# A change to a kernel

A Trainium2 kernel in raw Bass. Each change is traced through the code before it is run; then its result is given, and at the end why.

## The inputs

From the reference program:

~~~python
D_MODEL = 1024
BATCH = 1
SEQ = 1024
DEPTH = 2
DEC_BATCH = 8
DEC_SEQ = 8
PAST_LEN = 256
PAGE_SIZE = 128
MI_HEADS = 4
MI_DQK = 64
MI_DV = 128
MI_CHUNK = 64
GD_HEADS = 4
GD_DK = 128
GD_DV = 128
GD_CONV = 4
GD_CHUNK = 64
NSA_HEADS = 8
NSA_KV_HEADS = 2
HEAD_DIM = 64
CMP_BLOCK = 32
CMP_STRIDE = CMP_BLOCK // 2
CMP_HIDDEN = 256
SEL_BLOCK = 64
SEL_TOPN = 16
WINDOW = 512
FORCE_SCORE = 1e4
FOX_HEADS = 8
Q_BLOCK = 128
N_BUCKETS = 32
MAX_DISTANCE = 128
D_FF = 4 * D_MODEL
EPS = 1e-6
NEG_BIG = -1e30
N_EVEN = (DEPTH + 1) // 2
N_ODD = DEPTH // 2
MI_QKW = MI_HEADS * MI_DQK
MI_VW = MI_HEADS * MI_DV
GD_KW = GD_HEADS * GD_DK
GD_VW = GD_HEADS * GD_DV
GD_CONV_CH = 2 * GD_KW + GD_VW
EVEN_SPLITS = (MI_QKW, MI_QKW, MI_VW, MI_VW, MI_HEADS, MI_HEADS,
               GD_KW, GD_KW, GD_VW, GD_VW, GD_HEADS, GD_HEADS)
EVEN_MIX = MI_VW + GD_VW
NSA_KVW = NSA_KV_HEADS * HEAD_DIM
ODD_MIX = (NSA_HEADS + FOX_HEADS) * HEAD_DIM
kernel_name = 'hybrid_mlstm_gdn_nsa_fox_step'
~~~

The reference program's inputs, by name, type and shape:

~~~text
x_prompt: float32 [1, 1024, 1024]
x_sample: float32 [8, 8, 1024]
state_mlstm_c: float32 [1, 8, 4, 64, 128]
state_mlstm_n: float32 [1, 8, 4, 64]
state_mlstm_m: float32 [1, 8, 4]
state_gdn_s: float32 [1, 8, 4, 128, 128]
state_gdn_conv: float32 [1, 8, 3, 1536]
cache_nsa_kv: float32 [1, 20, 128, 4, 2, 64]
state_nsa_win: float32 [1, 8, 256, 2, 2, 64]
cache_fox_kv: float32 [1, 20, 128, 2, 8, 64]
cache_fox_logf: float32 [1, 20, 128, 8]
page_table: int32 [8, 2]
norm_mix: float32 [2, 1024]
norm_mlp: float32 [2, 1024]
norm_final: float32 [1024]
w_up: float32 [2, 1024, 4096]
w_down: float32 [2, 4096, 1024]
w_in_even: float32 [1, 1024, 3600]
w_out_even: float32 [1, 1024, 1024]
mi_b_i: float32 [1, 4]
mi_b_f: float32 [1, 4]
mi_norm: float32 [1, 512]
gd_conv_w: float32 [1, 4, 1536]
gd_a_log: float32 [1, 4]
gd_dt_bias: float32 [1, 4]
gd_norm: float32 [1, 128]
w_in_odd: float32 [1, 1024, 2848]
w_out_odd: float32 [1, 1024, 1024]
nsa_cmp_pos: float32 [1, 2, 32, 64]
nsa_cmp_w1: float32 [1, 2, 2048, 256]
nsa_cmp_w2: float32 [1, 2, 256, 64]
fox_b_f: float32 [1, 8]
rel_bias: float32 [32, 8]
~~~

## The kernel

This version passes the check below. Parts that the changes do not touch are left out, as marked.

~~~python
from contextlib import ExitStack, contextmanager
import numpy as np
import concourse.bass as bass
from concourse import mybir
F32 = mybir.dt.float32
F32R = mybir.dt.float32r
I32 = mybir.dt.int32
ALU = mybir.AluOpType
ACT = mybir.ActivationFunctionType
AX = mybir.AxisListType.X
P = 128
DM = 1024
KT = DM // P
NPROMPT = 1024
NB, NT = 8, 8
NS = NB * NT
TOK = NPROMPT + NS
CH = 364
TP = 3 * CH
NC = NPROMPT // P
# ... lines 21 to 31 left out
        self.sem, self.values, self.count, self.first = handle, values, 0, not values
        self.seen = {}
    def mark(self, name, by=1):
        assert name not in self.seen, name
        self.count += by
        self.seen[name] = self.count
        return by
# ... lines 39 to 79 left out
def r32(ap):
    return bass.AP(tensor=ROUNDED[ap.tensor.name], offset=ap.offset, ap=ap.ap)
# ... lines 82 to 87 left out
def first_split(nc, pool, s, W, n=1):
    raw, half, one = W["raw"], W["half"], W["ones"][:].unsqueeze(1).to_broadcast([P, KT, P])
    pool.wait_ge(s["first_raw"], 16 * n)
    nc.gpsimd.tensor_tensor(r32(half[0][:, 0]), raw[:, 0], one, ALU.mult).then_inc(s["first_high"], 1)
    pool.wait_ge(s["first_high"], n)
    nc.gpsimd.tensor_tensor(r32(half[1][:, 0]), raw[:, 0], r32(half[0][:, 0]), ALU.subtract).then_inc(s["first_low"], 1)
    pool.wait_ge(s["first_low"], n)
def stream(pr, name, ps, W, tiles, following=None, arrive=(), leave=(), norm=None, store=None, halves=(), first=False):
    nc = pr.nc
    total = len(tiles)
    raw, half, one = W["raw"], W["half"], W["ones"][:].unsqueeze(1).to_broadcast([P, KT, P])
    with pr.stage(name, steps=["pe", "act", "dve"], sems=["w0", "w1", "high", "split", "arrive", "leave", "stored", "raw0", "raw1"] + (FIRST if following else [])) as (block, s):
        pe_, act_, dve_ = s["pe"], s["act"], s["dve"]
# ... lines 101 to 107 stand in the diff
        def _(sp):
            def put(n):
                if store and n in store:
                    need(sp, tiles[n]["steps"][0][0], (n, 0))
# ... lines 112 to 138 left out
        def _(pool):
            pool.sem_inc(s["split"], 1)
            for g in range(1, total):
# ... lines 142 to 144 left out
                nc.gpsimd.tensor_tensor(r32(half[0][:, g % 2]), raw[:, g % 2], one, ALU.mult).then_inc(s["high"], 1)
                pool.wait_ge(s["high"], g)
                nc.gpsimd.tensor_tensor(r32(half[1][:, g % 2]), raw[:, g % 2], r32(half[0][:, g % 2]), ALU.subtract) \
# ... lines 148 to 150 left out
                first_split(nc, pool, s, W)
        @block.tensor
        def _(pe):
            def token_sums(squares):
# ... lines 155 to 160 stand in the diff
                pe.wait_ge(s["split"], n + 1)
                if n >= 2:
                    j = tiles[n - 2].get("release", len(tiles[n - 2]["steps"]) - 1)
                    need(pe, tiles[n - 2]["steps"][j][0], (n - 2, j))
                for k in range(KT):
# ... lines 166 to 170 left out
                    for a, b in HALVES:
                        if halves and n == 0 and (a, b) == (1, 0):
                            need(pe, "act", ("half_high", k))
                        if halves and n == 0 and (a, b) == (0, 1):
                            need(pe, "dve", ("half_low", k))
# ... lines 176 to 189 stand in the diff
            for n, t in enumerate(tiles):
                for j, (eng, f, *after) in enumerate(t["steps"]):
                    if eng != who:
# ... lines 193 to 201 left out
                    f(E, view[n % 2]).then_inc(on[who].sem, on[who].mark((n, j)))
        @block.scalar
        def _(act):
            def first_high(x):
                if first:
                    act.wait_ge(s[f"raw{x}"], 16)
                    nc.scalar.activation(r32(half[0][:, 0, 4 * x:4 * x + 4]), raw[:, 0, 4 * x:4 * x + 4], ACT.Copy) \
# ... lines 209 to 212 left out
            if norm:
# ... lines 214 to 217 left out
                nc.scalar.activation(norm["row"][:, 0:NPROMPT], row8, ACT.Copy).then_inc(act_.sem, act_.mark("row8"))
                nc.scalar.activation(norm["row"][:, NPROMPT:TP], row_end, ACT.Copy).then_inc(act_.sem, act_.mark("row"))
            for k, (x, hi, lo) in enumerate(halves):
                nc.scalar.activation(r32(hi), x, ACT.Copy).then_inc(act_.sem, act_.mark(("half_high", k)))
                if k in (1, 2):
                    first_high(k - 1)
            steps_of("act", act, nc.scalar)
# ... lines 225 to 230 stand in the diff
                    out, x, g, hi = norm["lows"][k]
                    V.scalar_tensor_tensor(out=r32(out), in0=x, scalar=g, in1=r32(hi), op0=ALU.mult, op1=ALU.subtract) \
                        .then_inc(dve_.sem, dve_.mark(("norm_low", k)))
                lows = list(range(len(norm["lows"])))
                if norm["total"] is not None:
                    V.memset(r, 1.0).then_inc(dve_.sem, dve_.mark("r"))
                    for k in lows[0:2]:
                        low(k)
# ... lines 239 to 241 left out
                    for k in lows[2:4]:
                        low(k)
# ... lines 244 to 249 left out
                for k in lows:
                    low(k)
            def first_low(x):
                if first:
                    need(dve, "act", ("first_high", x))
                    V.tensor_tensor(r32(half[1][:, 0, 4 * x:4 * x + 4]), raw[:, 0, 4 * x:4 * x + 4], r32(half[0][:, 0, 4 * x:4 * x + 4]), ALU.subtract) \
# ... lines 256 to 262 left out
                if k in (1, 2):
                    first_low(k - 1)
            if arrive:
                dve.wait_ge(s["arrive"], 16 * len(arrive))
# ... lines 267 to 278 stand in the diff
    hist_in, wrow = state[0:24, 0:1536], state[0:4, 1536:3072]
    with ExitStack() as c:
        with pr.stage("loadx", steps=["pe", "act", "dve", "pool"], sems=["x0", "x1", "pad", "state", "ident", "gains", "ones"] + FIRST) as (block, s):
            pe_, act_, dve_, pool_ = s["pe"], s["act"], s["dve"], s["pool"]
            def wide(i):
                return slice(P * i, P * i + (P if i < NC else TP - NPROMPT))
            def turned(i, j):
                return bank(ps, 2 * (i % 4) + j).rearrange("p (k t) -> p k t", k=4)[:, :, 0:token_rows(i)]
            @block.sync
            def _(sp):
                for i in range(NC + 1):
# ... lines 290 to 294 left out
                    sp.dma_start(xin[0:token_rows(i), i % 2, :], src).then_inc(s[f"x{i % 2}"], 16)
# ... lines 296 to 307 left out
            def _(pe):
                for i in range(NC + 1):
                    r = token_rows(i)
# ... lines 311 to 333 left out
            def _(pool):
                nc.gpsimd.memset(plain[:, :, TOK:TP], 0.0).then_inc(s["pad"], 1)
                pool.wait_ge(s["pad"], 1)
                for i in range(NC + 1):
                    pool.wait_ge(act_.sem, act_.at(("high", i, 0)))
                    nc.gpsimd.tensor_tensor(r32(xT[:, 0:4, wide(i)]), xT[:, 0:4, wide(i)], r32(hn[:, 0:4, wide(i)]), ALU.subtract) \
                        .then_inc(pool_.sem, pool_.mark(("low", i)))
                    pool.wait_ge(pool_.sem, pool_.at(("low", i)))
# ... lines 342 to 344 left out
            def _(act):
                def step(name, ins):
                    ins.then_inc(act_.sem, act_.mark(name))
                for i in range(NC + 1):
                    r = token_rows(i)
# ... lines 350 to 357 left out
                    for j in (0, 1):
                        act.wait_ge(dve_.sem, dve_.at(("scaled", i, j)))
                        w = slice(4 * j, 4 * j + 4)
                        step(("high", i, j), nc.scalar.activation(r32(hn[:, w, wide(i)]), xT[:, w, wide(i)], ACT.Copy))
# ... lines 362 to 364 left out
            def _(dve):
                V = nc.vector
                def step(name, ins):
                    ins.then_inc(dve_.sem, dve_.mark(name))
                step("ones", V.memset(rstd, float(DM)))
                step("pad", V.memset(xT[:, :, TOK:TP], 0.0))
# ... lines 371 to 376 left out
                def lower(i):
                    dve.wait_ge(act_.sem, act_.at(("high", i, 1)))
                    step(("low", i), V.tensor_tensor(r32(xT[:, 4:8, wide(i)]), xT[:, 4:8, wide(i)], r32(hn[:, 4:8, wide(i)]), ALU.subtract))
                for i in range(NC + 1):
                    r = token_rows(i)
# ... lines 382 to 397 left out
def mlstm(pr, I, O, C, Z, GC, RT, G, gam, blocks, bufs, ps):
# ... lines 399 to 411 left out
    batches = (slice(0, 5), slice(5, 7), slice(7, 9))
# ... lines 413 to 420 left out
    def cols(i):
        return slice(P * i, P * i + token_rows(i))
    def wide(i):
        return slice(P * i, P * i + (P if i < NC else TP - NPROMPT))
    def hp(h):
        return slice(64 * (h % 2), 64 * (h % 2) + 64)
# ... lines 427 to 434 left out
    with pr.stage("mlstm", steps=["pe", "act", "dve", "pool"], sems=["sel", "masks", "later", "state", "blocks", "gam", "gate", "st"]) as (block, s):
        pe_, act_, dve_, pool_ = s["pe"], s["act"], s["dve"], s["pool"]
        @block.sync
        def _(sp):
# ... lines 439 to 442 left out
            for x in range(2):
                sl = slice(64 * x, 64 * x + 64)
# ... lines 445 to 455 left out
            for x in range(2):
                sl = slice(64 * x, 64 * x + 64)
# ... lines 458 to 463 left out
            for x in range(2):
                sl = slice(64 * x, 64 * x + 64)
# ... lines 466 to 471 left out
        def _(pe):
            def need(st, name):
                pe.wait_ge(st.sem, st.at(name))
            def done(m, name):
                m.then_inc(pe_.sem, pe_.mark(name))
            for i in range(NC + 1):
                m = pe.transpose(ps[0:token_rows(i), 512 * 5 + P * i:512 * 5 + P * i + P], RT[:, cols(i)], C["ident"][:])
            done(m, "cols")
            pe.wait_ge(s["sel"], 16)
            for y in (0, 1):
                for x in (0, 1):
                    row = C["sel"][:, 4 + 2 * y + x, 0:64]
                    pe.matmul(bank(ps, 4)[hp(x), 16 * y:16 * y + NC], row, RT[:, P - 1:NPROMPT:P], start=True, stop=True)
                    m = pe.matmul(bank(ps, 4)[hp(x), 16 * y + 8:16 * y + 8 + NB], row, RT[:, NPROMPT + NT - 1:TOK:NT], start=True, stop=True)
            done(m, "ends")
            def prepare(i):
                k, r, cc = order.index(i), token_rows(i), cols(i)
# ... lines 489 to 509 left out
            def read_out(i):
                k, r = order.index(i), token_rows(i)
# ... lines 512 to 548 left out
            def turn_back(k):
                i = order[k]
                r = token_rows(i)
# ... lines 552 to 578 left out
        def _(act):
            A = nc.scalar
            def need(st, name):
                act.wait_ge(st.sem, st.at(name))
            def step(name, ins):
                ins.then_inc(act_.sem, act_.mark(name))
            def prepare(i):
                k, r = order.index(i), token_rows(i)
# ... lines 587 to 599 left out
            def squares(i):
                k, r = order.index(i), token_rows(i)
# ... lines 602 to 632 left out
        def _(pool):
            E = nc.gpsimd
            def need(st, name):
                pool.wait_ge(st.sem, st.at(name))
            def step(name, ins):
                ins.then_inc(pool_.sem, pool_.mark(name))
                pool.wait_ge(pool_.sem, pool_.at(name))
# ... lines 640 to 655 left out
            for k in range(NC + 1):
                w = wide(order[k])
                need(act_, ("high", k))
                step(("low", k), E.tensor_tensor(r32(Z[:, 4:8, w]), Z[:, 4:8, w], r32(Z[:, 0:4, w]), ALU.subtract))
        @block.vector
        def _(dve):
            V = nc.vector
            def step(name, ins):
                ins.then_inc(dve_.sem, dve_.mark(name))
            def need(st, name):
                dve.wait_ge(st.sem, st.at(name))
# ... lines 667 to 677 left out
            def decay(i):
                r, mask = token_rows(i), C["maskS"] if i == NC else C["maskP"]
# ... lines 680 to 687 left out
            def weights(i):
                r = token_rows(i)
# ... lines 690 to 715 left out
            def out(i):
                k, r = order.index(i), token_rows(i)
# ... lines 718 to 741 left out
            def scaled(k):
                r = token_rows(order[k])
# ... lines 744 to 747 left out
            def gated(k):
                i = order[k]
                r = token_rows(i)
# ... lines 751 to 788 left out
def deltanet(pr, I, O, C, Z, GC, RT, beta_rows, G, gam, W, following, bufs, ps):
# ... lines 790 to 808 left out
    U, V, VT = (early([P, 32, 32]) for n in range(3))
# ... lines 810 to 817 left out
    mm = late([P, 2, 2, 4, P])
# ... lines 819 to 823 left out
    def half(n, x):
        return bank(ps, n)[:, 256 * x:256 * x + 256].rearrange("p (h t) -> p h t", h=4)
    GB, TK, TV, KKT, QKT = (b4(n) for n in range(5))
    T1s, Xs, XTs, WTs, VNTs, Os, VNs = half(5, 0), half(5, 1), half(6, 0), half(6, 1), half(7, 0), half(7, 1), b4(5)
# ... lines 828 to 832 left out
    def cols(i):
        return slice(P * i, P * i + token_rows(i))
    def wide(i):
        return slice(P * i, P * i + (P if i < NC else TP - NPROMPT))
# ... lines 837 to 844 left out
    with pr.stage("delta", steps=["pe", "act", "dve", "pool"], sems=["state", "beta", "low", "lower", "inverse"] + [f"x{i}" for i in range(NC)] + ["out", "last", "gate0", "gate1"] + FIRST) as (block, s):
        pe_, act_, dve_, pool_ = s["pe"], s["act"], s["dve"], s["pool"]
        @block.sync
        def _(sp):
            sp.dma_start(beta, beta_rows[:, 0:NPROMPT].rearrange("h (c t) -> h c t", t=32)).then_inc(s["beta"], 16)
            sp.dma_start(Sb, I["state_gdn_s"][0].rearrange("b h k v -> k (b h) v")).then_inc(s["state"], 16)
            for i in range(NC):
                sp.wait_ge(dve_.sem, dve_.at(("mt", i)))
                for b in range(4):
                    w = slice(32 * b, 32 * b + 32)
                    sp.dma_start(LOW[:, i, w, :].rearrange("h p t -> p h t"), mt[w, i, :, w]).then_inc(s["low"], 16)
            sp.wait_ge(s["low"], 16 * 4 * NC)
# ... lines 857 to 870 left out
            for k in range(NC + 1):
# ... lines 872 to 877 left out
                sp.dma_start(gate[:, k % 2, :, 0:token_rows(i)], G[4:8, :, cols(i)].rearrange("h p t -> p h t")).then_inc(s[f"gate{k % 2}"], 16)
            sp.wait_ge(s["last"], 16)
        @block.tensor
        def _(pe):
            def need(st, name):
                pe.wait_ge(st.sem, st.at(name))
            def done(mm_, name):
                mm_.then_inc(pe_.sem, pe_.mark(name))
            def prepare(i):
                r, cc, k = token_rows(i), cols(i), order.index(i)
# ... lines 888 to 926 left out
            def sample_rest():
# ... lines 928 to 931 left out
                for h in hs:
                    m = pe.matmul(VNTs[:, h], bvs[0:r8, h], xts[0:r8, h], start=True, stop=False)
                    for b in range(NB):
                        w = slice(NT * b, NT * (b + 1))
# ... lines 936 to 944 left out
                for h in hs:
                    m = pe.matmul(Os[:, h], vns[0:r8, h], ats[0:r8, h], start=True, stop=False)
                    for b in range(NB):
                        w = slice(NT * b, NT * (b + 1))
# ... lines 949 to 1007 left out
            def turn_back(k):
                r = token_rows(order[k])
# ... lines 1010 to 1057 left out
        def _(act):
            A = nc.scalar
            def need(st, name):
                act.wait_ge(st.sem, st.at(name))
            def step(name, ins):
                ins.then_inc(act_.sem, act_.mark(name))
            def prepare(i):
                r, k = token_rows(i), order.index(i)
# ... lines 1066 to 1105 left out
            def root(k):
                i = order[k]
                r = token_rows(i)
# ... lines 1109 to 1137 left out
        def _(pool):
            G_ = nc.gpsimd
            def need(st, name):
                pool.wait_ge(st.sem, st.at(name))
            def step(name, ins):
                ins.then_inc(pool_.sem, pool_.mark(name))
                pool.wait_ge(pool_.sem, pool_.at(name))
            def decayed(i):
                need(act_, ("eg", i))
                need(pe_, ("KQ", i))
                r = token_rows(i)
# ... lines 1149 to 1176 left out
            def low(k):
                w = wide(order[k])
                need(act_, ("high", k))
                step(("low", k), G_.tensor_tensor(r32(Z[:, 16:20, w]), Z[:, 16:20, w], r32(Z[:, 8:12, w]), ALU.subtract))
            parts(0)
            for i in range(1, NC):
# ... lines 1183 to 1195 left out
                if i >= 3:
                    low(i - 3)
            for k in range(NC - 3, NC + 1):
                low(k)
        @block.vector
        def _(dve):
            V_ = nc.vector
            def step(name, ins):
                ins.then_inc(dve_.sem, dve_.mark(name))
            def need(st, name):
                dve.wait_ge(st.sem, st.at(name))
# ... lines 1207 to 1213 left out
            def prepare(i):
                r, D = token_rows(i), dtile(i)
# ... lines 1216 to 1273 left out
            def scaled(k):
                i = order[k]
                r = token_rows(i)
# ... lines 1277 to 1284 left out
            def gated(k):
# ... lines 1286 to 1288 left out
                r = token_rows(i)
# ... lines 1290 to 1320 left out
def layer0_products(pr, I, O, C, hn, low, Z, zg, GC, RT, row, rstd, W, conv_state, gate_tile, G, beta_rows, saved, room, ps):
# ... lines 1322 to 1328 left out
    quarter = [slice(32 * q, 32 * q + 4) for q in range(4)]
# ... lines 1330 to 1335 left out
    units = [gate_tile[:, CH * n:CH * (n + 1)] for n in range(3)]
# ... lines 1337 to 1354 left out
    raw, half, one = W["raw"], W["half"], W["ones"][:].unsqueeze(1).to_broadcast([P, KT, P])
    with pr.stage("products", steps=["pe", "act", "dve", "pool"],
                  sems=["w0", "w1", "high", "split", "small", "keep", "saved", "beta", "st", "G0", "G1"]) as (block, s):
        pe_, act_, dve_, pool_ = s["pe"], s["act"], s["dve"], s["pool"]
# ... lines 1359 to 1365 stand in the diff
            sp.wait_ge(pool_.sem, pool_.at("gate_zero"))
            for q, c0 in enumerate([1536, 1540, 3592, 3596]):
                sp.dma_start(raw[:, 1, :, 32 * q:32 * q + 4], w[:, c0:c0 + 4].rearrange("(k p) m -> p k m", p=P),
                             allow_slow_non_contiguous=True).then_inc(s["w1"], 16)
# ... lines 1370 to 1408 left out
        def _(pool):
            G_ = nc.gpsimd
            def step(name, ins):
                ins.then_inc(pool_.sem, pool_.mark(name))
                pool.wait_ge(pool_.sem, pool_.at(name))
# ... lines 1414 to 1417 left out
            for g in range(1, total):
# ... lines 1419 to 1421 left out
                G_.tensor_tensor(r32(half[0][:, g % 2]), raw[:, g % 2], one, ALU.mult).then_inc(s["high"], 1)
                pool.wait_ge(s["high"], g)
                G_.tensor_tensor(r32(half[1][:, g % 2]), raw[:, g % 2], r32(half[0][:, g % 2]), ALU.subtract).then_inc(s["split"], 1)
        @block.tensor
        def _(pe):
            claimed = []
            def need(st, name):
                pe.wait_ge(st.sem, st.at(name))
            def claim(what):
# ... lines 1431 to 1435 left out
                return view[what]
            def product(g):
                acc = claim(("product", g))
                pe.wait_ge(s["split"], g + 1)
# ... lines 1440 to 1446 stand in the diff
                need(act_, ("sq", j))
                for c in range(3):
                    mm = pe.matmul(unit_sums[32 * c:32 * c + 8], sumsel[:, j, :], sq[j % 2][:, CH * c:CH * (c + 1)], start=(j == 0), stop=(j == 7))
                mm.then_inc(pe_.sem, pe_.mark(("sums", j)))
            def turn(q):
                if q:
                    need(dve_, ("GC", q - 1))
                for i in range(4 * q, min(4 * q + 4, NC + 1)):
                    r = token_rows(i)
# ... lines 1456 to 1463 left out
            def spread(j):
                acc = claim(("spread", j))
                for x in (1, 2):
                    for c in range(3):
# ... lines 1468 to 1479 stand in the diff
                    need(dve_, "no_sums")
                    sums(0)
                if 4 <= g <= 10:
# ... lines 1483 to 1497 left out
        def _(act):
            A = nc.scalar
            def step(name, ins):
                ins.then_inc(act_.sem, act_.mark(name))
            def need(st, name):
                act.wait_ge(st.sem, st.at(name))
            need(pe_, "row")
            step("row8", A.activation(row[:, 0:NPROMPT], row8, ACT.Copy))
            step("row", A.activation(row[:, NPROMPT:TP], row_end, ACT.Copy))
# ... lines 1507 to 1551 left out
        @block.vector
        def _(dve):
            V = nc.vector
            def step(name, ins):
# ... lines 1556 to 1561 stand in the diff
                z, b = Z[:, 8 + j, :], j % 2
                ys = y[b][:, NPROMPT:TOK].rearrange("p (b t) -> p b t", t=NT)
                zs = z[:, NPROMPT:TOK].rearrange("p (b t) -> p b t", t=NT)
                step(("xs0", j), V.tensor_copy(xs[:, b, :, 0:3], hist[:, j, :].rearrange("p (b t) -> p b t", t=3)))
# ... lines 1566 to 1597 left out
            def gates_5():
                step("m_p", V.tensor_tensor_scan(R["m"][:, 0:NPROMPT], R["lf"][:, 0:NPROMPT], R["li"][:, 0:NPROMPT], 0.0, ALU.add, ALU.max))
                for b in range(NB):
                    w_ = slice(NPROMPT + NT * b, NPROMPT + NT * (b + 1))
                    step(("m_s", b), V.tensor_tensor_scan(R["m"][:, w_], R["lf"][:, w_], R["li"][:, w_], m0[:, b:b + 1], ALU.add, ALU.max))
                step("m_pad", V.memset(R["m"][:, TOK:TP], 0.0))
# ... lines 1604 to 1607 left out
                step("mp2", V.tensor_copy(R["mp"][:, NPROMPT:TOK].rearrange("h (b t) -> h b t", t=NT),
                                          m0.rearrange("h (b o) -> h b o", o=1).broadcast_to([4, NB, NT])))
            def gates_6():
# ... lines 1611 to 1617 left out
                step("m_out", V.tensor_copy(mout[:, 1:1 + NB], R["m"][:, NPROMPT + NT - 1:TOK:NT]))
# ... lines 1619 to 1624 left out
            for g in range(total):
                what = ("product", g)
                need(pe_, what)
                acc = view[what]
                if g == 0:
                    need(act_, "row")
                if g == 1:
                    step(("free", what), V.tensor_tensor(v3(zg[:]), acc, v3(row[:]), ALU.mult))
# ... lines 1633 to 1637 left out
                elif g in gate_of:
# ... lines 1639 to 1641 left out
                    step(("free", what), V.tensor_tensor(v3(gt[n % 2]), acc, v3(row[:]), ALU.mult))
                else:
# ... lines 1644 to 1650 left out
                    if mlstm_of.get(g) in (2, 3):
                        step(("free", what), V.scalar_tensor_tensor(out=v3(dst), in0=acc, scalar=0.125, in1=v3(row[:]), op0=ALU.mult, op1=ALU.mult))
                    else:
                        step(("free", what), V.tensor_tensor(v3(dst), acc, v3(row[:]), ALU.mult))
# ... lines 1655 to 1688 left out
                if g in mlstm_of:
# ... lines 1690 to 1692 left out
                    step(("free", what), V.tensor_tensor(v3(Z[:, 8 + j, :]), v3(Z[:, 8 + j, :]), view[what], ALU.mult))
def residual_tiles(ws, x, xT, first, total=None, squares=None, high=None, low=None, gcols=None, rounded=True, need={}):
    tiles = []
    for n in range(8):
        def add(e, acc, n=n):
            return e.tensor_tensor(v3(xT[:, n, :]), v3(xT[:, n, :]), acc, ALU.add)
        def square(e, acc, n=n):
            return e.activation(squares(n) if n else total, xT[:, n, :], ACT.Square)
        def scaled(e, acc, n=n):
            dst = high[:, n, :]
            return e.activation(r32(dst) if rounded else dst, xT[:, n, :], ACT.Copy, scale=gcols[:, n:n + 1])
        def sum_up(e, acc, n=n):
            return e.tensor_tensor(total, total, squares(n), ALU.add)
        def lower(e, acc, n=n):
            return e.scalar_tensor_tensor(out=r32(low[:, n, :]), in0=xT[:, n, :], scalar=gcols[:, n:n + 1], in1=r32(high[:, n, :]),
# ... lines 1708 to 1710 left out
        if total is not None:
# ... lines 1712 to 1715 left out
            if low is not None:
# ... lines 1717 to 1719 left out
def mlp(I, layer, xT, x, u, row, **ending):
    wu, wd = I["w_up"][layer], I["w_down"][layer]
    tiles = []
    for i in range(DFF // DM):
        for n in range(8):
            def scaled(e, acc, n=n):
                return e.tensor_tensor(v3(u[1][:, n, :]), acc, v3(row), ALU.mult)
            def square(e, acc, n=n):
                return e.scalar_tensor_tensor(out=u[1][:, n, :], in0=u[1][:, n, :], scalar=0.0, in1=u[1][:, n, :], op0=ALU.max, op1=ALU.mult)
            def high(e, acc, n=n):
                return e.activation(r32(u[0][:, n, :]), u[1][:, n, :], ACT.Copy)
            def low(e, acc, n=n):
                return e.tensor_tensor(r32(u[1][:, n, :]), u[1][:, n, :], r32(u[0][:, n, :]), ALU.subtract)
            tiles.append(dict(w=wu[:, i * DM + P * n:i * DM + P * (n + 1)], x=x, release=0,
                              steps=[("dve", scaled), ("dve", square), ("act", high), ("dve", low)]))
# ... lines 1735 to 1744 left out
def layer0(pr, I, O, Cc, xT, hn, wslots, row, rstd, gcols, ps):
    nc = pr.nc
    flat = xT[:].rearrange("p k t -> p (k t)")
    half = [wslots[:, 0:2], wslots[:, 2:4]]
# ... lines 1749 to 1752 left out
    with ExitStack() as c:
# ... lines 1754 to 1758 left out
        with ExitStack() as c2:
            W = {"raw": c2.enter_context(nc.sbuf_tensor("raw0", [P, 2, KT, P], F32)), "half": half, "ones": Cc["ones"]}
# ... lines 1761 to 1765 left out
            load_x(pr, I, xT, hn, Z[:, 12:20, :], zflat[:, 5 * TP:5 * TP + 2 * DM].rearrange("p (a d) -> p a d", a=2), Z[:, 4, 0:DM], zflat, hist, wcol, identr[:],
                   gcols, rstd, Cc, ps, (W, [dict(w=w[:, 1544:1544 + P])]))
            layer0_products(pr, I, O, Cc, hn, xT, Z, zg, GC, RT, row, rstd, W, (hist, wcol), gate_tile, G, beta_rows, saved, small, ps)
        wflat, hflat = wslots[:].rearrange("p a k m -> p (a k m)"), hn[:].rearrange("p k t -> p (k t)")
        last = residual_tiles(lambda n: I["w_out_even"][0][:, P * n:P * (n + 1)],
                              (Tiles(Z, [0, 1, 2, 3, 8, 9, 10, 11]), Tiles(Z, [4, 5, 6, 7, 16, 17, 18, 19])), xT, 0,
                              total=row[:], squares=lambda n: zg[:], high=hn, gcols=gcols[:, 1])
        with ExitStack() as c2:
# ... lines 1774 to 1779 left out
            W0 = {"raw": RT[:, 0:KT * P].rearrange("p (a k m) -> p a k m", a=1, k=KT), "half": half, "ones": Cc["ones"]}
            deltanet(pr, I, O, C, Z, GC, RT, beta_rows, G, gam, W0, last, [flat, hflat, wflat, row[:], zg[:], more[:]], ps)
        with ExitStack() as c2:
            W = {"raw": c2.enter_context(nc.sbuf_tensor("raw1", [P, 2, KT, P], F32)), "half": half, "ones": Cc["ones"]}
# ... lines 1784 to 1795 left out
def panel_split(nc, pool, sem, done, panel, n, x):
# ... lines 1797 to 1800 left out
    hi, lo = (h[:, 4 * x:4 * x + 4] for h in panel["half"][n % 2])
# ... lines 1802 to 1806 left out
def token_major(pr, I, O, W, xs, panel, total, rstd, stage_buf, gates, ones, ps):
# ... lines 1808 to 1810 left out
    with pr.stage("tokmajor", steps=["pe", "act", "dve"],
                  sems=["w0", "w1", "first0", "first1", "first2", "first3", "halves", "gs", "hist", "rowvalid", "pages"] + [f"out{k}" for k in range(NSL)]) as (block, s):
        pe_, act_, dve_ = s["pe"], s["act"], s["dve"]
# ... lines 1814 to 1821 left out
        def firsts(q):
            half = [r32(h[:, 2 * q:2 * q + 2, :]) for h in panel["half"][0]]
            return panel["raw"][:, q // 2, 2 * (q % 2):2 * (q % 2) + 2, :], half
# ... lines 1825 to 1833 left out
        def _(sp):
# ... lines 1835 to 1844 left out
            for u, (n, i) in enumerate(units):
# ... lines 1846 to 1850 left out
                r = token_rows(i)
                src = stage_buf[0:r, u % NSL, 0:(256 if n == 1 else 512)]
                so = s[f"out{u % NSL}"]
                rows = slice(P * i, P * i + r)
# ... lines 1855 to 1870 left out
            sp.wait_ge(s["hist"], 16)
            sp.wait_ge(s["pages"], 16)
            for k in range(NSL):
                sp.wait_ge(s[f"out{k}"], 16 * stores[k])
# ... lines 1875 to 1881 stand in the diff
                r, m = token_rows(i), PANELS[n][1]
                if i == 0 and n:
                    pe.wait_ge(s["halves"], 4 * n)
                if u >= 4:
                    e = eng(u - 4)
                    pe.wait_ge(e.sem, e.at(("read", u - 4)))
                for k in range(KT):
                    if u == 0 and k % 2 == 0:
                        pe.wait_ge(dve_.sem, dve_.at(("first_low", k // 2)))
                    for a, b in HALVES:
                        mm = pe.matmul(bank(ps, u % 4)[0:r, 0:m], r32(xs[b][:, k, P * i:P * i + r]), r32(panel["half"][n % 2][a][:, k, 0:m]),
                                       start=(k == 0 and (a, b) == HALVES[0]), stop=(k == KT - 1 and (a, b) == HALVES[-1]))
                mm.then_inc(pe_.sem, pe_.mark((n, i)))
        def half(e, st, par):
            for u, (n, i) in enumerate(units):
                if u % 2 != par:
                    continue
                r, m = token_rows(i), 256 if n == 1 else 512
# ... lines 1900 to 1916 left out
        def _(act):
# ... lines 1918 to 1924 left out
            half(act, act_, 0)
# ... lines 1926 to 1929 left out
        def _(dve):
# ... lines 1931 to 1943 left out
            half(dve, dve_, 1)
# ... lines 1945 to 1970 left out
        pe_, act_, dve_ = s["pe"], s["act"], s["dve"]
        @block.sync
        def _(sp):
            def need(st, name):
                sp.wait_ge(st.sem, st.at(name))
# ... lines 1976 to 2027 left out
            def need(st, name):
                pe.wait_ge(st.sem, st.at(name))
# ... lines 2030 to 2116 left out
            def need(st, name):
                act.wait_ge(st.sem, st.at(name))
            def step(name, ins):
                ins.then_inc(act_.sem, act_.mark(name))
# ... lines 2121 to 2152 left out
            def step(name, ins):
                ins.then_inc(dve_.sem, dve_.mark(name))
            def need(st, name):
                dve.wait_ge(st.sem, st.at(name))
# ... lines 2157 to 2205 left out
def fox_attention(pr, I, O, C, T, mix, two, rest, ps):
# ... lines 2207 to 2211 left out
    V, prob, mixq = rest([P, NC, 4, 3 * HD]), rest([P, 3, 512]), rest([P, NC, 2, HD])
# ... lines 2213 to 2224 left out
    own = [slice(0, 64), slice(64, 128)]
    aug = [64, 0]
    depth = [slice(0, 67), slice(0, P)]
# ... lines 2228 to 2252 left out
    def width(n):
        u, kt = steps[n]
        return P * max(0, kt - 4 * units[u][1])
    with pr.stage("fox", steps=["pe", "act", "dve", "pool"], sems=["k0", "k1", "v", "cst", "copy0", "copy1", "row0", "row1"]) as (block, s):
        pe_, act_, dve_, pool_ = s["pe"], s["act"], s["dve"], s["pool"]
# ... lines 2258 to 2300 left out
        def _(pe):
            def need(st, name):
                pe.wait_ge(st.sem, st.at(name))
            def scores(n):
                u, kt = steps[n]
                h, q = units[u]
                x, c = h % 2, width(n)
                cols = slice(512 * q + c, 512 * q + 512)
                keys = slice(P * kt, P * (kt + 1))
# ... lines 2310 to 2397 left out
        def _(act):
            def need(st, name):
                act.wait_ge(st.sem, st.at(name))
# ... lines 2401 to 2409 left out
            for n in range(N + 1):
                if n < N:
                    u, kt = steps[n]
                    c = width(n)
# ... lines 2414 to 2456 left out
            def step(name, ins):
                ins.then_inc(dve_.sem, dve_.mark(name))
            def need(st, name):
                dve.wait_ge(st.sem, st.at(name))
# ... lines 2461 to 2529 left out
def nsa_attention(pr, I, O, C, W, T, mix, two, rest, ps):
# ... lines 2531 to 2537 left out
    V = {"sel": rest([P, NC, 3 * HD]), "win": rest([P, NC, 3 * HD]), "cmp": rest([64, 3 * HD])}
# ... lines 2539 to 2548 left out
    own = [slice(0, 64), slice(64, 128)]
# ... lines 2550 to 2591 left out
    with pr.stage("nsa", steps=["pe", "act", "dve", "pool"],
                  sems=["k", "v", "cst", "qs", "vc", "copy_k", "copy0", "copy1", "copy2", "row0", "row1", "row2"]) as (block, s):
        pe_, act_, dve_, pool_ = s["pe"], s["act"], s["dve"], s["pool"]
# ... lines 2595 to 2646 left out
        def _(pe):
            def need(st, name):
                pe.wait_ge(st.sem, st.at(name))
            def scores(n):
                u, kind, kt = steps[n]
                g, i = units[u]
                keys = slice(0, 8 * i + 8) if kind == "cmp" else slice(P * kt, P * (kt + 1))
# ... lines 2654 to 2753 left out
            def need(st, name):
                act.wait_ge(st.sem, st.at(name))
# ... lines 2756 to 2828 left out
        def _(dve):
            V_ = nc.vector
            def step(name, ins):
                ins.then_inc(dve_.sem, dve_.mark(name))
            def need(st, name):
                dve.wait_ge(st.sem, st.at(name))
# ... lines 2835 to 2899 left out
            for g, n in ((0, 4), (1, 64)):
                to = slice(aug[g], aug[g] + n)
# ... lines 2902 to 2941 left out
def sample_attention(pr, I, O, C, W, T, mix, arena, ps):
# ... lines 2943 to 2952 left out
    with pr.stage("sample", steps=["pe", "act", "dve", "pool"], sems=["in0", "in1", "in2", "new", "same", "mask"]) as (block, s):
        pe_, act_, dve_, pool_ = s["pe"], s["act"], s["dve"], s["pool"]
        KT = [bank(ps, n % 2).rearrange("p (x k) -> p x k", x=2) for n in range(3)]
# ... lines 2956 to 2966 left out
        def _(sp):
# ... lines 2968 to 2976 left out
            sp.dma_start(new[:, 256:512], W["win"][NPROMPT:TOK]).then_inc(s["new"], 16)
# ... lines 2978 to 2987 left out
            def need(st, name):
                pe.wait_ge(st.sem, st.at(name))
# ... lines 2990 to 3071 left out
            def need(st, name):
                act.wait_ge(st.sem, st.at(name))
            def step(name, ins):
                ins.then_inc(act_.sem, act_.mark(name))
# ... lines 3076 to 3102 left out
            def need(st, name):
                pool.wait_ge(st.sem, st.at(name))
            def step(name, ins):
                ins.then_inc(pool_.sem, pool_.mark(name))
                pool.wait_ge(pool_.sem, pool_.at(name))
# ... lines 3108 to 3120 left out
        def _(dve):
            V = nc.vector
            def step(name, ins):
                ins.then_inc(dve_.sem, dve_.mark(name))
            def need(st, name):
                dve.wait_ge(st.sem, st.at(name))
# ... lines 3127 to 3135 left out
            for h in range(H):
                g, x = h // 4, h % 2
                src = Q[64 * x:64 * x + 64, h // 2, NPROMPT:TOK].rearrange("p (b t) -> p b t", t=NT)
# ... lines 3139 to 3141 left out
            for h in range(H):
                g, x = h // 4, h % 2
                src = Q[64 * x:64 * x + 64, 4 + h // 2, NPROMPT:TOK].rearrange("p (b t) -> p b t", t=NT)
# ... lines 3145 to 3174 left out
            for h in range(H):
                g, x = h // 4, h % 2
                dst = mix[64 * x:64 * x + 64, h // 2, NPROMPT:TOK].rearrange("p (b t) -> p b t", t=NT)
                step(("on", h), V.tensor_copy(dst, OUTN[64 * g:64 * g + 64, :, NT * h:NT * (h + 1)]))
                dst = mix[64 * x:64 * x + 64, 4 + h // 2, NPROMPT:TOK].rearrange("p (b t) -> p b t", t=NT)
                step(("of", h), V.tensor_copy(dst, OUTF[64 * x:64 * x + 64, h // 2, :, NT * x:NT * (x + 1)]))
            step("pad", V.memset(mix[:, :, TOK:TP], 0.0))
def layer1(pr, I, O, C, xT, hn, wslots, row, rstd, ps):
    nc = pr.nc
    W = {"win": nc.dram_tensor("win_rows", [TOK, 256], F32).ap(), "gates": nc.dram_tensor("gate_rows", [NS, 24], F32).ap()}
    xflat, wflat = xT[:].rearrange("p k t -> p (k t)"), wslots[:].rearrange("p a k m -> p (a k m)")
    with ExitStack() as c:
# ... lines 3187 to 3197 left out
        with ExitStack() as c2:
# ... lines 3199 to 3203 left out
            panel = {"w": w, "raw": praw, "ones": C["ones"],
                     "half": [(block(qflat[:, 0:4096]), block(qflat[:, 4096:8192])), (block(wflat), wide[:])]}
            token_major(pr, I, O, W, (hn, xT), panel, row[:], rstd, rows, T["gates"], C["ones"], ps)
        tiles = []
        for n in range(8):
            def scaled(e, acc, n=n):
                return e.scalar_tensor_tensor(out=v3(T["Q"][:, n, :]), in0=acc, scalar=HD ** -0.5, in1=v3(row[:]), op0=ALU.mult, op1=ALU.mult)
            c0 = P * n if n < 4 else FQ0 + P * (n - 4)
            tiles.append(dict(w=w[:, c0:c0 + P], x=(hn, xT), steps=[("dve", scaled)]))
        with ExitStack() as c2:
            w1 = c2.enter_context(nc.sbuf_tensor("cmp_w1", [P, 2, 16, 256], F32))
            with nc.sbuf_tensor("raw2", [P, 2, KT, P], F32) as raw:
                Wq = {"raw": raw, "half": [wslots[:, 0:2], wslots[:, 2:4]], "ones": C["ones"]}
# ... lines 3217 to 3221 left out
        with ExitStack() as c2:
            more = two_ways(nc, c2, "more2", [P, 12672])
            fox_attention(pr, I, O, C, T, hn, Arena(more[:], row[:, 512:TP]), Arena(xflat, wflat), ps)
            nsa_attention(pr, I, O, C, W, T, hn, Arena(more[:]), Arena(xflat, wflat), ps)
        with ExitStack() as c2:
            more = c2.enter_context(nc.sbuf_tensor("more3", [P, 12000], F32))
            sample_attention(pr, I, O, C, W, T, hn, Arena(xflat, wflat, more[:]), ps)
def write_y(pr, O, C, scaled, total, rstd, rows, ps):
    nc = pr.nc
    with pr.stage("writey", steps=["pe", "act", "dve"], sems=["y0", "y1"]) as (block, s):
        pe_, act_, dve_ = s["pe"], s["act"], s["dve"]
        sums = bank(ps, 7)[:, 0:NC + 1]
# ... lines 3234 to 3240 stand in the diff
                r = token_rows(i)
                if i >= 3:
                    pe.wait_ge(act_.sem, act_.at(i - 3))
# ... lines 3244 to 3247 left out
        def half(e, st, b):
            for i in range(NC + 1):
                r = token_rows(i)
# ... lines 3251 to 3257 left out
        def _(act):
# ... lines 3259 to 3261 left out
            half(act, act_, 0)
        @block.vector
        def _(dve):
# ... lines 3265 to 3271 left out
            half(dve, dve_, 1)
        @block.sync
        def _(sp):
            for i in range(NC + 1):
# ... lines 3276 to 3278 left out
                sp.dma_start(dst, rows[0:token_rows(i), i % 2, :]).then_inc(s[f"y{i % 2}"], 16)
# ... lines 3280 to 3349 left out
def program(nc, I, O, values):
    pr = Program(nc, values)
    with ExitStack() as c:
# ... lines 3353 to 3360 left out
        with ExitStack() as c2:
            hn = two_ways(nc, c2, "hn", [P, KT, TP])
            wslots = two_ways(nc, c2, "wslots", [P, 4, KT, P])
            layer0(pr, I, O, C, xT, hn, wslots, row, rstd, gcols, ps)
            half = [wslots[:, 0:2], wslots[:, 2:4]]
            flat = xT[:].rearrange("p k t -> p (k t)")
            saved = nc.dram_tensor("x_saved1", [P, KT * TP], F32).ap()
            for layer in (0, 1):
                with ExitStack() as c3:
                    low = two_ways(nc, c3, f"low{layer}", [P, KT, TP])
                    raw = c3.enter_context(nc.sbuf_tensor(f"rawm{layer}", [P, 2, KT, P], F32))
                    W = {"raw": raw, "half": half, "ones": C["ones"]}
                    u = [two_ways(nc, c3, f"u{layer}{n}", [P, KT, TP]) for n in (0, 1)]
                    x, hidden, lows = (hn, low), u, [(low[:, k, :], xT[:, k, :], gcols[:, 1, k:k + 1], hn[:, k, :]) for k in range(KT)]
                    if layer:
                        last = residual_tiles(lambda n: I["w_out_odd"][0][:, P * n:P * (n + 1)], (low, hn), xT, 0,
                                              total=row[:], squares=lambda n: u[1][:, n, :], high=u[0], low=u[1], gcols=gcols[:, 3])
                        x, hidden, lows = u, (low, hn), []
                        ending = dict(total=row[:], squares=lambda n: u[1][:, n, :], high=u[0], gcols=gcols[:, 4], rounded=False)
                        store = None
                    else:
                        ending = dict(total=row[:], squares=lambda n: low[:, n, :], high=hn, low=xT, gcols=gcols[:, 2])
                        store = {56 + n: (saved[:, TP * n:TP * (n + 1)], xT[:, n, :]) for n in range(KT)}
                    tiles = mlp(I, layer, xT, x, hidden, row[:], **ending)
                    if layer:
                        stream(pr, "wout1", ps, W, last, following=tiles, arrive=[(flat, saved)], first=True,
                               halves=[(hn[:, k, :], low[:, k, :], hn[:, k, :]) for k in range(KT)])
# ... lines 3388 to 3390 left out
                    if layer:
                        write_y(pr, O, C, u[0], row[:], rstd, low[:].rearrange("p k t -> p (k t)")[:, 0:2 * DM].rearrange("p (a n) -> p a n", a=2), ps)
                        continue
                with ExitStack() as c3:
# ... lines 3395 to 3399 left out
                    layer1(pr, I, O, C1, xT, hn, wslots, row, rstd, ps)
# ... lines 3401 to 3424 left out
~~~

## The check

Each version is built for the chip and then run in the instruction-level simulator with its race detector on. The run must end, and the outputs must be finite and agree with the reference within bounds. A version can fail by a data race, a semaphore race, a deadlock, NaN or inf, wrong values, a read of memory that it has not written, or a refusal by the build. The simulator fills memory that was never written with NaN and refuses most reads of bytes that still belong to an earlier tile.

## Change 1, to the kernel above

~~~diff
--- before.py
+++ after.py
@@ -101,7 +101,7 @@
         on = {"act": act_, "dve": dve_}
         view = [ps[:, 1536 * k:1536 * (k + 1)].rearrange("p (c n) -> p c n", n=512)[:, :, 0:CH] for k in (0, 1)]
         sums, row8, row_end = bank(ps, 7)[:, 0:NC + 1], ps[:, 3072:4096], bank(ps, 2)[:, CH:CH + TP - NPROMPT]
-        width = [min(P, TP - P * i) for i in range(NC + 1)]
+        width = [token_rows(i) for i in range(NC + 1)]
         def need(e, who, name):
             e.wait_ge(on[who].sem, on[who].at(name))
         @block.sync
@@ -155,6 +155,7 @@
                 for i in range(NC + 1):
                     mm = pe.matmul(sums[0:width[i], i:i + 1], squares[:, P * i:P * i + width[i]], W["ones"][:, 0:1], start=True, stop=True)
                 mm.then_inc(pe_.sem, pe_.mark("sums"))
+            need(pe, "dve", ("pads", 1))
             if norm and norm["total"] is not None:
                 token_sums(norm["total"])
             for n, t in enumerate(tiles):
@@ -176,14 +177,14 @@
                         if norm and n == 0 and norm["lows"] and (a, b) == (0, 1):
                             need(pe, "dve", ("norm_low", k))
                         for c in range(3):
-                            mm = pe.matmul(view[n % 2][:, c, :], r32(half[a][:, n % 2, k, :]),
-                                           r32(t["x"][b][:, k, CH * c:CH * (c + 1)]),
+                            mm = pe.matmul(view[n % 2][:, c, filled(c)], r32(half[a][:, n % 2, k, :]),
+                                           r32(t["x"][b][:, k, chunk(c)]),
                                            start=(k == 0 and (a, b) == HALVES[0]), stop=(k == KT - 1 and (a, b) == HALVES[-1]))
                 mm.then_inc(pe_.sem, pe_.mark(("product", n)))
                 if norm and n == 0:
                     need(pe, "dve", "diag")
                     for i in range(NC + 1):
-                        dst = row8[:, P * i:P * i + P] if i < NC else row_end
+                        dst = row8[:, P * i:P * i + P] if i < NC else row_end[:, 0:NS]
                         mm = pe.matmul(dst, W["ones"][0:width[i]], norm["diag"][0:width[i], i, 0:width[i]], start=True, stop=True)
                     mm.then_inc(pe_.sem, pe_.mark("spread"))
         def steps_of(who, e, E):
@@ -225,6 +226,8 @@
         @block.vector
         def _(dve):
             V = nc.vector
+            for k in (0, 1):
+                V.memset(view[k][:, 2, TOK - 2 * CH:CH], 0.0).then_inc(dve_.sem, dve_.mark(("pads", k)))
             if norm:
                 r = norm["r"]
                 def low(k):
@@ -267,12 +270,16 @@
             steps_of("dve", dve, V)
 def token_means(V, dve_, r, sums):
     V.tensor_scalar(r[:, 0:NC], sums[:, 0:NC], 1.0 / DM, EPS, ALU.mult, ALU.add).then_inc(dve_.sem, dve_.mark("mean0"))
-    w = TP - NPROMPT
+    w = NS
     V.tensor_scalar(r[0:w, NC:NC + 1], sums[0:w, NC:NC + 1], 1.0 / DM, EPS, ALU.mult, ALU.add).then_inc(dve_.sem, dve_.mark("mean"))
 def v3(ap):
     return ap.rearrange("p (c n) -> p c n", n=CH)
 def token_rows(i):
     return P if i < NC else NS
+def chunk(c):
+    return slice(CH * c, min(CH * (c + 1), TOK))
+def filled(c):
+    return slice(0, min(CH, TOK - CH * c))
 def load_x(pr, I, xT, hn, plain, xin, junk, state, hist, wcol, identr, gcols, rstd, C, ps, following):
     nc = pr.nc
     gcol, ident, gains = gcols[:, 0], C["ident"], state[0:40, 3072:3072 + P]
@@ -1359,7 +1366,7 @@
         sets = [ps[:, 1536 * k:1536 * (k + 1)].rearrange("p (c n) -> p c n", n=512)[:, :, 0:CH] for k in (0, 1)]
         view = {u: sets[n % 2] for n, u in enumerate(order)}
         row8, row_end, unit_sums, turned = ps[:, 3072:4096], bank(ps, 2)[:, CH:CH + TP - NPROMPT], bank(ps, 6)[:, 0:CH], bank(ps, 7)
-        width = [min(P, TP - P * i) for i in range(NC + 1)]
+        width = [token_rows(i) for i in range(NC + 1)]
         diag = GC
         @block.sync
         def _(sp):
@@ -1440,7 +1447,7 @@
                 for k in range(KT):
                     for a, b in HALVES:
                         for c in range(3):
-                            mm = pe.matmul(acc[:, c, :], r32(half[a][:, g % 2, k, :]), r32((hn, low)[b][:, k, CH * c:CH * (c + 1)]),
+                            mm = pe.matmul(acc[:, c, filled(c)], r32(half[a][:, g % 2, k, :]), r32((hn, low)[b][:, k, chunk(c)]),
                                            start=(k == 0 and (a, b) == HALVES[0]), stop=(k == KT - 1 and (a, b) == HALVES[-1]))
                 mm.then_inc(pe_.sem, pe_.mark(("product", g)))
             def sums(j):
@@ -1468,12 +1475,13 @@
                         p = slice(32 * c, 32 * c + 8)
                         mm = pe.matmul(acc[:, c, :], r32(identr[p, 32 * c + j:32 * c + j + 1]).broadcast_to([8, P]), r32(units[x][p, :]), start=(x == 1), stop=(x == 2))
                 mm.then_inc(pe_.sem, pe_.mark(("spread", j)))
+            need(dve_, ("pads", 1))
             for g in range(total):
                 product(g)
                 if g == 0:
                     need(dve_, "diag")
                     for i in range(NC + 1):
-                        dst = row8[:, P * i:P * i + P] if i < NC else row_end
+                        dst = row8[:, P * i:P * i + P] if i < NC else row_end[:, 0:NS]
                         mm = pe.matmul(dst, W["ones"][0:width[i]], diag[0:width[i], i, 0:width[i]], start=True, stop=True)
                     mm.then_inc(pe_.sem, pe_.mark("row"))
                 if g == 2:
@@ -1556,6 +1564,8 @@
                 ins.then_inc(dve_.sem, dve_.mark(name))
             def need(st, name):
                 dve.wait_ge(st.sem, st.at(name))
+            for x in (0, 1):
+                step(("pads", x), V.memset(sets[x][:, 2, TOK - 2 * CH:CH], 0.0))
             step("zero", V.memset(bias, 0.0))
             step("diag", V.tensor_tensor(diag[:], C["ident"][:].unsqueeze(1).to_broadcast([P, NC + 1, P]), rstd.unsqueeze(2).to_broadcast([P, NC + 1, P]), ALU.mult))
             def convolve(j):
@@ -1875,7 +1885,7 @@
         @block.tensor
         def _(pe):
             for i in range(NC + 1):
-                w = min(P, TP - P * i)
+                w = token_rows(i)
                 mm = pe.matmul(sums[0:w, i:i + 1], total[:, P * i:P * i + w], ones[:, 0:1], start=True, stop=True)
             mm.then_inc(pe_.sem, pe_.mark("sums"))
             for u, (n, i) in enumerate(units):
@@ -3234,7 +3244,7 @@
         @block.tensor
         def _(pe):
             for i in range(NC + 1):
-                w = min(P, TP - P * i)
+                w = token_rows(i)
                 mm = pe.matmul(sums[0:w, i:i + 1], total[:, P * i:P * i + w], C["ones"][:, 0:1], start=True, stop=True)
             mm.then_inc(pe_.sem, pe_.mark("sums"))
             for i in range(NC + 1):
~~~

### Trace

1. The hunks in order.
- `stream`: `width[8]` goes from 68 to 64.
- PE waits on `("pads", 1)` before `token_sums` and the products.
- Product matmuls use `filled(c)`/`chunk(c)`, and the ninth spread matmul writes `row_end[:, 0:NS]`.
- DVE zeroes `view[k][:, 2, 360:364]`, in bank 2 and bank 5.
- `token_means` takes 64 partitions, and the two slice helpers are new.
- `layer0_products`: the same width, wait, products, row spread and memsets on `sets`.
- `token_major` and `write_y`: the sums use 64 tokens.

2. Shapes. TOK = 1024 + 64 = 1088, TP = 1092, CH = 364.
- c=0: `chunk` is 0:364 and `filled` is 0:364.
- c=1: 364:728, and min(364, 724) = 364.
- c=2: 728:1088, and min(364, 360) = 360.

Output and moving counts agree: 364, 364, 360. Each stays within one bank's 512 fp32, and the counts are even. The memset covers TOK − 728 = 360 up to 364, four fp32 columns. VectorE may write 4-byte dtypes to PSUM, so the operand is legal.

3. Do the memsets race with PE? In `stream`, `need(pe, "dve", ("pads", 1))` stands before `token_sums` and before tile 0. The DVE memsets are the first DVE instructions, and the second one's count covers the first because the queue is FIFO. In products the wait stands before `product(0)`, and what precedes it on PE is definitions. ACT touches PSUM first in `row8`, after a PE mark. Banks 2 and 5 therefore have one user during the memsets. The wait cannot cycle, because the memsets wait for nothing printed.

4. Are later reads of the pads ordered after the memset? A DVE or ACT step on tile n waits for `("product", n)`. PE marks that only after its own wait on `("pads", 1)`. The chain is memset → PE → reader, so DVE reading its own write does not depend on queue order alone.

5. Does a product with `start=True` damage the zeros? As the Trainium skill's PSUM page states, the first matmul clears the bank's written-bits but not its data, and only TensorE changes those bits. No product matmul names columns 360:364, so nothing accumulates there and the zero persists for n = 0, 2, 4 and so on in `view[0]`, and for odd n in `view[1]`. Reading a column whose bit is clear is already exercised: the `row_end` matmul clears bank 2 after product 0, and product 0's columns are read afterwards.

6. `row_end` is `bank(ps, 2)[:, 364:432]`, 68 columns. The matmul now fills 364:428, yet `A.activation(row[:, NPROMPT:TP], row_end, ACT.Copy)` still reads all 68. Who wrote 428:432? In `load_x`, `turned(i, j)` uses `bank(ps, 2*(i % 4) + j)` with `k=4` blocks of `token_rows(i)`. For i=1, j=0 this is bank 2 with 128 columns per block, 512 in all, on every partition; i=5 does the same. That runs before products, so the four columns hold finite transposed x and not the NaN fill. The write lies in an earlier stage. Later stages leave matmul or transpose results there (for example `TV` in `b4(2)`, and token-major's 512-column units with u % 4 = 2). These are finite wherever their inputs are, though many of those lines are left out.

7. So `row[:, 1088:1092]` becomes arbitrary but finite. In `stream`, `scaled` multiplies it by an accumulator pad of exactly 0, giving 0. `square`, `high` and `low` then keep 0. The residual `add` adds 0 to xT's pad, so the total's pad stays tame.

8. Products has another writer of the pads: `spread(j)` writes `acc[:, c, :]` with all 364 columns, taking the last four from `units`. Does that undo the memset? Yes: a later product in the same set inherits the spread's pad values. Spreads come after all eight `sums(j)`, whose chain runs `start=(j == 0)` to `stop=(j == 7)`. Every q/k convolution product, and the gate product g=1, therefore still sees zero pads; li and lf pads match the old ones. The unit values are inverse-root-like and finite. Later products get finite pad values times finite row pads, in Z or gate tiles.

9. Can those nonzero pads reach a real token? The `m_p` and `m_s` scans stop at NPROMPT or at each `w_` of 8, and `m_pad` is rewritten. Chunk work uses `cols(i)`, which has 64 columns at i=8. `wide(8)` subtracts pad from pad elementwise. The matmuls that once read 1088:1092 now stop at TOK through `chunk(2)`. Even before, a column affected only its own output column. Deltanet's gate loads use `cols(i)`. No printed path crosses columns.

10. Sums and diagonals. `sums[0:64, 8:9]` is written and `token_means` reads partitions 0:64, which matches. `V.memset(r, 1.0)` fills the remaining rows in `stream`. Spread takes `diag[0:64, 8, 0:64]` against `ones[0:64]`: contraction 64, 128 output partitions, 64 columns, equal to the new destination. In `load_x`, rstd is set with `V.memset(rstd, float(DM))` and rows use `token_rows`. Token-major and writey narrow their PE writers in step with `token_means`; their DVE lines are left out, and a call with the old 68 rows is not shown.

11. Names and counts. `("pads", k)` is marked once per k in each stage, so `mark`'s assertion holds as long as `seen` starts empty per stage, as repeated names such as `"sums"` and `"row"` require. `at` for a name marked later in code is already used by PE for `"diag"`. `token_rows`, `chunk` and `filled` are module-level, resolved at call time.

12. Weighing. No race, cycle or illegal operand was found. The riskiest access is the 68-column copy from `row_end`, whose last four columns are stale. It is closed against NaN by the full-bank transposes of `turned(1, 0)`, and against wrong values by the zero pads and by `chunk(2)` ending at TOK. What remains is a non-finite stale value from an unprinted stage, or an unprinted pad consumer in products after the spreads. The forecast is a pass.

Verdict before the run: it passes the check (chance of passing: 80 in 100).

### Result

The version passed the check. It also gave the right result on a Trainium2 chip.

## Why change 1 passed

A near version produced NaN or inf:

~~~text
NonfiniteError: dt.float32@xT_set:[[8736, 128], [1, 1092]]_acted has 86 nonfinite elements, 0.06152701465201465%
~~~

From that version to this one:

~~~diff
--- before.py
+++ after.py
@@ -156,4 +156,5 @@
                     mm = pe.matmul(sums[0:width[i], i:i + 1], squares[:, P * i:P * i + width[i]], W["ones"][:, 0:1], start=True, stop=True)
                 mm.then_inc(pe_.sem, pe_.mark("sums"))
+            need(pe, "dve", ("pads", 1))
             if norm and norm["total"] is not None:
                 token_sums(norm["total"])
@@ -226,4 +227,6 @@
         def _(dve):
             V = nc.vector
+            for k in (0, 1):
+                V.memset(view[k][:, 2, TOK - 2 * CH:CH], 0.0).then_inc(dve_.sem, dve_.mark(("pads", k)))
             if norm:
                 r = norm["r"]
@@ -1473,4 +1476,5 @@
                         mm = pe.matmul(acc[:, c, :], r32(identr[p, 32 * c + j:32 * c + j + 1]).broadcast_to([8, P]), r32(units[x][p, :]), start=(x == 1), stop=(x == 2))
                 mm.then_inc(pe_.sem, pe_.mark(("spread", j)))
+            need(dve_, ("pads", 1))
             for g in range(total):
                 product(g)
@@ -1561,4 +1565,6 @@
             def need(st, name):
                 dve.wait_ge(st.sem, st.at(name))
+            for x in (0, 1):
+                step(("pads", x), V.memset(sets[x][:, 2, TOK - 2 * CH:CH], 0.0))
             step("zero", V.memset(bias, 0.0))
             step("diag", V.tensor_tensor(diag[:], C["ident"][:].unsqueeze(1).to_broadcast([P, NC + 1, P]), rstd.unsqueeze(2).to_broadcast([P, NC + 1, P]), ALU.mult))
~~~

The product matmuls now fill only columns 0:360 of the third group, since `filled(2)` ends at 1088 − 728 = 360. The vector steps still use the whole 364-column view. In `residual_tiles`, `add` puts all of `acc` into `xT[:, n, :]`, and `square` and `scaled` then read that block on the scalar engine.

The line that keeps this right is `V.memset(view[k][:, 2, TOK - 2 * CH:CH], 0.0)`, once for each view. `need(pe, "dve", ("pads", 1))` orders both memsets before the first matmul, and so before any step that waits for a product. Later products in the stream never name those four columns. By the Trainium skill's PSUM page, `first_mm` clears written-bits and not data, so the zeros last.

The near version lacks the memsets and the wait. Its message names a `[[8736, 128], [1, 1092]]` access of `xT`: one block of 128 × 1092 = 139776 elements. 86 are nonfinite, which is the printed 0.0615%, and 86 fits inside the 128 × 4 = 512 pad elements. The suffix `_acted` makes one of the scalar reads likely. Whether the bad values were stale ones or grew through `add` and the squaring, the message does not say.

The rule, from the code: every column a scalar or vector step of this kernel reads needs a value that is and stays finite, even a column no token uses.

The trace in hindsight. The forecast was right. Steps 4, 5 and 7 decided it: memset before PE before reader, zeros untouched by `start=True`, and zero added to xT's pad. One sentence of step 9 is too broad: it says that the matmuls that once read 1088:1092 now stop at TOK. In products, `sums(j)` still reads `sq[j % 2][:, CH * c:CH * (c + 1)]`, which is 728:1092 for c=2, and `spread(j)` still reads all 364 columns of `units`. This does no harm to tokens, because each moving column reaches only its own output column. Step 12 ranked the `row_end` copy as the riskiest access; the near version failed on xT instead, fed by the accumulator pads that step 7 treats. The pass settles the doubt about non-finite stale values in 428:432 for this run. Step 8's order of spreads and sums, step 6's contents left by later stages, and step 10's DVE readers in token-major and writey rested on left-out lines.

To carry over. When a matmul is narrowed but its readers keep the full padded view, find who writes the leftover PSUM columns, whether that write is ordered before the first reader, and whether any later matmul in the stage names those columns.
